# A change to a kernel

A Trainium2 kernel in raw Bass. Each change is traced through the code before it is run; then its result is given, and at the end why.

## The inputs

From the reference program:

~~~python
D_MODEL = 1024
BATCH = 1
SEQ = 512
DEPTH = 2
DEC_BATCH = 1
DEC_SEQ = 32
PAST_LEN = 256
CHUNK = 64
QBLK = 128
RBLK = 16
N_AB = (DEPTH + 1) // 2
N_CD = DEPTH // 2
A_HEADS = 4
A_DK = 128
A_DV = 128
B_HEADS = 4
B_DK = 64
B_DV = 128
B_GATE_RANK = 16
B_GATE_NORM = 16.0
C_HEADS = 8
C_HD = 64
D_HEADS = 8
D_KV_HEADS = 2
D_HD = 64
IDX_HEADS = 4
IDX_DIM = 64
IDX_TOPK_MAX = 256
IDX_SCALE = (IDX_DIM ** -0.5) * (IDX_HEADS ** -0.5)
FFN_HIDDEN = ((8 * D_MODEL // 3 + 255) // 256) * 256
AB_SIZES = (A_HEADS * A_DK, A_HEADS * A_DK, A_HEADS * A_DV, A_HEADS * A_DV,
            B_HEADS * B_DK, B_HEADS * B_DK, B_HEADS * B_DV, B_HEADS * B_DV, B_GATE_RANK)
AB_IN = sum(AB_SIZES)
AB_MIX = A_HEADS * A_DV + B_HEADS * B_DV
CD_SIZES = (C_HEADS * C_HD, C_HEADS * C_HD, C_HEADS * C_HD, C_HEADS,
            D_HEADS * D_HD, D_KV_HEADS * D_HD, D_KV_HEADS * D_HD, IDX_HEADS * IDX_DIM, IDX_DIM, IDX_HEADS)
CD_IN = sum(CD_SIZES)
F32 = jnp.float32
def setup_inputs(seed: int = 0) -> dict:
    key = jax.random.key(seed)
    ks = iter(jax.random.split(key, 32))
    def nrm(shape, scale=1.0, offset=0.0):
        return offset + scale * jax.random.normal(next(ks), shape, dtype=F32)
    return {
        'x_prompt': nrm((BATCH, SEQ, D_MODEL)),
        'x_sample': nrm((DEC_BATCH, DEC_SEQ, D_MODEL)),
        'state_hgrn': nrm((N_AB, DEC_BATCH, A_HEADS, A_DK, A_DV), 0.5),
        'state_gla': nrm((N_AB, DEC_BATCH, B_HEADS, B_DK, B_DV), 1.0),
        'cache_fox_k': nrm((N_CD, DEC_BATCH, PAST_LEN, C_HEADS, C_HD)),
        'cache_fox_v': nrm((N_CD, DEC_BATCH, PAST_LEN, C_HEADS, C_HD)),
        'cache_fox_logf': jax.nn.log_sigmoid(nrm((N_CD, DEC_BATCH, PAST_LEN, C_HEADS), 0.5, 2.0)),
        'cache_dsa_k': nrm((N_CD, DEC_BATCH, PAST_LEN, D_KV_HEADS, D_HD)),
        'cache_dsa_v': nrm((N_CD, DEC_BATCH, PAST_LEN, D_KV_HEADS, D_HD)),
        'cache_dsa_ik': nrm((N_CD, DEC_BATCH, PAST_LEN, IDX_DIM)),
        'norm_mix': nrm((DEPTH, D_MODEL), 0.05, 1.0),
        'norm_ffn': nrm((DEPTH, D_MODEL), 0.05, 1.0),
        'norm_final': nrm((D_MODEL,), 0.05, 1.0),
        'ab_w_in': nrm((N_AB, D_MODEL, AB_IN), D_MODEL ** -0.5),
        'ab_w_out': nrm((N_AB, AB_MIX, D_MODEL), AB_MIX ** -0.5),
        'hgrn_lb_logits': nrm((N_AB + 1, A_HEADS * A_DK), 0.5),
        'hgrn_gnorm': nrm((N_AB, A_DV), 0.05, 1.0),
        'gla_w_gk': nrm((N_AB, B_GATE_RANK, B_HEADS * B_DK), B_GATE_RANK ** -0.5),
        'gla_b_gk': nrm((N_AB, B_HEADS * B_DK), 0.1),
        'gla_gnorm': nrm((N_AB, B_DV), 0.05, 1.0),
        'cd_w_in': nrm((N_CD, D_MODEL, CD_IN), D_MODEL ** -0.5),
        'cd_w_out': nrm((N_CD, CD_MIX, D_MODEL), CD_MIX ** -0.5),
        'fox_f_bias': nrm((N_CD, C_HEADS), 0.1, 2.0),
        'ffn_w_in': nrm((DEPTH, D_MODEL, 2 * FFN_HIDDEN), D_MODEL ** -0.5),
        'ffn_w_out': nrm((DEPTH, FFN_HIDDEN, D_MODEL), FFN_HIDDEN ** -0.5),
    }
def setup_inputs(seed=0):
    import zlib
    import numpy as np
    out = dict(_drawn_inputs(seed))
    spreads = {}
    factors = {}
    for name, (base, spread) in spreads.items():
        noise = np.random.default_rng([zlib.crc32(name.encode()), seed]).standard_normal(out[name].shape)
        drawn = base * np.exp(spread * noise) if base else spread * noise
        out[name] = __import__('jax').numpy.asarray(drawn.astype(out[name].dtype))
    for name, factor in factors.items():
        out[name] = (out[name] * factor).astype(out[name].dtype)
    return out
~~~

## The kernel

This version passes the check below. Parts that the changes do not touch are left out, as marked.

~~~python
from contextlib import ExitStack
import concourse.bass as bass
from concourse import mybir
ALU = mybir.AluOpType
ACT = mybir.ActivationFunctionType
F32 = mybir.dt.float32
F32R = mybir.dt.float32r
BF16 = mybir.dt.bfloat16
U32 = mybir.dt.uint32
AX_X = mybir.AxisListType.X
P = 128
SLOTS = 4
# ... lines 13 to 15 left out
        self.eng, self.sem, self.n = eng, sem, 0
# ... lines 17 to 23 left out
def build(nc, I, O):
    D = I["x_prompt"].shape[2]
    TP = I["x_prompt"].shape[1]
    TS = I["x_sample"].shape[1]
    T = TP + TS
    KT = D // P
    NT = TP // P
    HALF = T // 2
    AH, ADK, ADV = I["state_hgrn"].shape[2:]
    BH, BDK, BDV = I["state_gla"].shape[2:]
    PAST, CH, HD = I["cache_fox_k"].shape[2:]
# ... lines 35 to 40 left out
    BLK = 32
    MID = BLK // 2 - 1
    NB = TP // BLK
# ... lines 44 to 70 left out
    OFG = DKV * HD + 4 * IDX + IDX + 4
    TBW = OFG + CH
# ... lines 73 to 78 left out
            plan.append(cols(w, k, 2, c0, n))
    units = [("b", t) for t in range(BH // 2)] + [("a", u) for u in range(AH)]
    NU = len(units)
    section(w_ab, AI, AH * ADV)
    C_LR = len(plan)
    plan.append(cols(w_ab, 0, KT, BLR, RANK))
    order = [0, "norm0", C_LR]
    c_key, c_query, c_gates = [], [], [[] for _ in units]
    def unit_chunk(chunks, c0):
        chunks.append(len(plan))
        order.append(len(plan))
        plan.append(cols(w_ab, 0, KT, c0, P))
    def plan_key(u):
        if u < NU:
            kind, i = units[u]
            if kind == "b":
                order.append(("gk", u))
# ... lines 96 to 102 left out
    C_BV = len(plan)
# ... lines 104 to 110 left out
        for e, c0 in enumerate([AG + i * P] if kind == "a" else [BG + 2 * i * P, BG + (2 * i + 1) * P]):
# ... lines 112 to 126 left out
    C_M1 = len(plan)
# ... lines 128 to 130 left out
    C_CK = [len(plan) + t for t in range(4)]
    for t in range(4):
        plan.append(cols(w_cd, 0, KT, CK + t * P, P))
    C_CQ = []
    for t in range(4):
        if t == 2:
            C_CV = len(plan)
# ... lines 138 to 147 left out
    for m in range(KT):
        ch = [(whole, (KT, P), slice(0, 4), w_cdo[0:4 * P, m * P:(m + 1) * P].rearrange("(k p) n -> p k n", p=P))]
        for g in range(2):
            r0 = 4 * P + g * 4 * HD
            ch.append((slice(g * HD, g * HD + HD), (KT, P), slice(4, 8),
                       w_cdo[r0:r0 + 4 * HD, m * P:(m + 1) * P].rearrange("(k p) n -> p k n", p=HD)))
# ... lines 154 to 158 left out
    use = [0] * SLOTS
    for c, ch in enumerate(plan):
        use[c % SLOTS] += 16 * len(ch)
        landed.append(use[c % SLOTS])
    order += [c for c in range(C_O0, C_END) if not (C_M1 < c < C_M1 + 4 or C_CV < c < C_CV + 4)]
    order.insert(order.index(C_M1) + 1, "norm")
    jof = {key: j for j, key in enumerate(order)}
    for c0 in (0, C_BV, C_M1, C_CV):
        for c in range(c0 + 1, c0 + 4):
            jof[c] = jof[c0]
    with ExitStack() as ctx:
        def sb(name, shape, dt=F32):
            return ctx.enter_context(nc.sbuf_tensor(name, shape, dt))
        sems = {}
        def sem(name):
            if name not in sems:
                sems[name] = ctx.enter_context(nc.semaphore(name))
            return sems[name]
        xT = sb("xT", [P, KT, T])
        xh, xl = sb("x_hi", [P, KT, T], F32R), sb("x_lo", [P, KT, T], F32R)
# ... lines 179 to 189 stand in the diff
        used = [0]
        def area(n):
# ... lines 192 to 194 left out
        raw_landed = [sem(f"raw_landed{s}") for s in range(SLOTS)]
        hi_done, lo_done, chunk_done = sem("hi_done"), sem("lo_done"), sem("chunk_done")
        job_done = sem("job_done")
        pair_free = [sem("pair_free0"), sem("pair_free1")]
        dve_s, act_s, pe_s, pool_s = sem("dve_s"), sem("act_s"), sem("pe_s"), sem("pool_s")
        s_par, s_const = sem("s_par"), sem("s_const")
# ... lines 201 to 206 stand in the diff
        o_hi, o_lo = sem("o_hi"), sem("o_lo")
        x_turned, y_turned, y_ready = sem("x_turned"), sem("y_turned"), sem("y_ready")
        s_out = sem("s_out")
        rows, prow = [], {}
        for names, src, n in [(("mix0", "mix1"), I["norm_mix"], 8), (("ffn0", "ffn1"), I["norm_ffn"], 8), (("final",), I["norm_final"], 8),
                              (("lb0", "lb1"), I["hgrn_lb_logits"], 4), (("ga",), I["hgrn_gnorm"], 1), (("gb",), I["gla_gnorm"], 1),
                              (("bgk",), I["gla_b_gk"], 2)]:
            at = sum(r[1] for r in rows)
            for j, name in enumerate(names):
                prow[name] = at + j * n
            src = src.rearrange("l (k p) -> (l k) p", p=P) if len(src.shape) == 2 else src.rearrange("(k p) -> k p", p=P)
            rows.append((src, n * len(names)))
        NPR = sum(r[1] for r in rows)
        def pc(name, k=0):
            return par[:, prow[name] + k:prow[name] + k + 1]
        eps_c = small[:, 0:1]
        X_COPIED = (3, 3, 3, 3, 4, 5, 6, 7)
        norm_names = ["mix0", "ffn0", "mix1", "ffn1", "final"]
        x_in = arena[:, 0:NT * D].rearrange("p (i d) -> p i d", i=NT)
        xs_in = arena[0:TS, NT * D:(NT + 1) * D]
        par_in = arena[0:NPR, 6000:6000 + P]
        NR = 4
# ... lines 229 to 231 left out
        rstd = sb("rstd", [P, T])[:, :]
        rcol = small[:, 44:44 + NT + 1]
# ... lines 234 to 245 left out
        def wait_freed(eng, c, it=0):
            eng.wait_ge(frees(c), jof[c] // 2 + 1 + 2 * it)
# ... lines 248 to 260 left out
        rst = area((NB + 1) * ADV).rearrange("p (n v) -> p n v", n=NB + 1)
# ... lines 262 to 264 left out
        m0_only = sb("m0_only", [P, BH * BDK + P + T // 2])[:, :]
        wgk = m0_only[0:RANK, 0:BH * BDK]
        matt = m0_only[:, BH * BDK:BH * BDK + P]
        smask = m0_only[:, BH * BDK + P:BH * BDK + P + T // 2].bitcast(BF16)
        cm = small[:, 1:25]
# ... lines 270 to 276 stand in the diff
        r_kt, r_ktm, r_att, r_attm, r_w, r_r, r_intra, r_o, r_ors, r_tm, r_ot, m0_out = (sem(n) for n in (
            "keys_turned", "keys_copied", "att_done", "att_masked", "update_done", "state_done", "intra_done", "o_done",
            "o_rstd", "o_normed", "o_turned", "m0_out"))
        rss = [small[:, 101 + 5 * e:106 + 5 * e] for e in range(2)]
# ... lines 281 to 327 left out
        SW = TBW - DKV * HD
        stage = x_area[:, PAST + 3 * T:PAST + 3 * T + (NT + 1) * SW].rearrange("p (i n) -> p i n", i=NT + 1)
        at = PAST + 3 * T + (NT + 1) * SW
# ... lines 331 to 337 left out
        s_m1in, s_m1c, c_turned, c_out, m1_out = (sem(n) for n in ("m1_in", "m1_const", "cache_turned", "cache_taken", "m1_out"))
        tb_out, i_turned, i_out, lf_biased, lf_abs, lf_ready, lf_turned, lf_out, cp_done = (sem(n) for n in (
            "tb_taken", "idx_turned", "idx_taken", "lf_biased", "lf_abs", "lf_ready", "lf_turned", "lf_taken", "cp_done"))
        sc_done, sc_relu, sc_acc, cv_out, k_turned, k_taken = (sem(n) for n in (
            "score_done", "score_relu", "score_added", "cv_taken", "k_turned", "k_taken"))
        at_m, at_l, at_mx, at_e, at_r, at_p, at_t, at_v, at_h, at_o = (sem(n) for n in (
            "att_masks", "att_logits", "att_max", "att_exp", "att_rec", "att_probs", "att_turned", "att_values",
# ... lines 345 to 350 stand in the diff
        NX = len(groups)
        NS = NX // 2
# ... lines 353 to 355 left out
        def _(sp):
            def load(c, it=0, at=None):
                if c >= SLOTS or not isinstance(it, int):
                    sp.wait_ge(lo_done, c - SLOTS + 1 + 4 * it)
                for parts, shape, sub, src in plan[c]:
                    v = raw[parts, c % SLOTS, 0:shape[0] * shape[1]].rearrange("p (k n) -> p k n", k=shape[0])
                    v = v[:, sub, :] if isinstance(sub, slice) else v[:, sub[0], sub[1]]
                    sp.dma_start(v, src if at is None else at).then_inc(raw_landed[c % SLOTS], 16)
# ... lines 364 to 374 left out
            for i in range(NT):
                sp.dma_start(x_in[:, i, :], I["x_prompt"][0, i * P:(i + 1) * P, :]).then_inc(x_landed[i], 16)
# ... lines 377 to 404 left out
        def _(pool):
# ... lines 406 to 456 left out
            for c in range(C_M1, C_O1 + LEAD):
                lo(c)
                if c - LEAD in C_CK + C_CQ:
# ... lines 460 to 462 left out
                    pool.tensor_tensor(tile, tile, rstd[:, :], ALU.mult).then_inc(k_scaled, 1)
# ... lines 464 to 468 left out
        def _(act):
            ch = Chain(act, act_s)
            def hi(c, it=0):
# ... lines 472 to 477 left out
                act.activation(wh[:, s, :], raw[:, s, :], ACT.Copy).then_inc(hi_done, 1)
            def first_x():
# ... lines 480 to 483 left out
                for k in (0, 2):
                    act.wait_ge(x_turned, k + 1)
                    act.activation(xT[:, k, 0:TP], ps[:, 4 + k, :], ACT.Copy).then_inc(xc_act, 1)
                act.wait_ge(s_part, 2)
                for k in range(KT):
                    if k in (0, 2):
                        act.wait_ge(xc_act, k // 2 + 1)
                    act.wait_ge(xc_dve, X_COPIED[k])
# ... lines 492 to 497 stand in the diff
                        act.wait_ge(s_acc, k - 2)
                    act.activation(acc if k == 0 else sq2[:, k % 2, :], xT[:, k, :], ACT.Square).then_inc(s_sq, 1)
                rms(0, 2)
                for k in range(KT):
                    act.wait_ge(s_nt, k + 1)
                    act.activation(xh[:, k, :], ntmp[:, k % NR, :], ACT.Copy).then_inc(s_nh, 1)
            def rms(n, b=6):
                act.wait_ge(s_ss, n + 1)
                act.wait_ge(s_const, 3)
                if n < 4:
                    ch.link(act.activation(two(rstd), ps[:, b:b + 2, 0:HALF], ACT.Ln, bias=eps_c, scale=1.0 / D))
                    act.activation(rstd, rstd, ACT.Exp, scale=-0.5).then_inc(s_rs, 1)
                if n in (0, 2, 4):
                    key = "norm" if n else "norm0"
                    for m, i0, i1 in token_tiles:
                        ins = act.activation(rcol[0:m, i0:i1], ps[0:m, b, HALF + i0:HALF + i1], ACT.Ln if n < 4 else ACT.Sqrt,
                                             bias=eps_c[0:m], scale=1.0 / D)
                    ins.then_inc(frees(key) if n < 4 else s_rt, 1)
                    if n == 4:
                        return
                    wait_freed(act, key)
                    for m, i0, i1 in token_tiles:
                        ins = act.activation(rcol[0:m, i0:i1], rcol[0:m, i0:i1], ACT.Exp, scale=-0.5)
                    ins.then_inc(s_rt, 1)
                    act.wait_ge(s_rt, n // 2 + 1)
            def next_x(n, c0, m):
                wait_freed(act, c0 + m)
                if n < 4:
                    act.activation(xh[:, m, :], xT[:, m, :], ACT.Copy, scale=pc(norm_names[n], m)).then_inc(s_nh, 1)
                if m >= 3:
                    act.wait_ge(s_acc, (KT - 1) * n + m - 2)
                act.activation(acc if m == 0 else sq2[:, m % 2, :], xT[:, m, :], ACT.Square).then_inc(s_sq, 1)
            def ffn_part(l, cb, itp, hx, n, last=False):
                with act.Fori(0, n // 2) as i:
                    it = itp + i
                    for k in range(4):
# ... lines 534 to 537 left out
                        else:
                            wait_freed(act, cb + k, it)
                            act.activation(oh[:, bass.ds(i * 2 + k // 2, 1), :], fh[:, k // 2:k // 2 + 1, :],
                                           ACT.Copy).then_inc(f_hi, 1)
# ... lines 542 to 560 left out
            def key_gates(u):
# ... lines 562 to 565 left out
                if kind == "a":
# ... lines 567 to 569 left out
                    act.activation(t2, t2, ACT.Ln).then_inc(u_act, 1)
                else:
                    act.wait_ge(gk_done, i + 1)
                    ch.link(act.activation(two(t1), pair(("gk", u)), ACT.Abs, bias=pc("bgk", i)))
                    ch.link(act.activation(t1, t1, ACT.Exp, scale=-1.0))
                    act.activation(t1, t1, ACT.Ln, bias=ones[:, 0:1]).then_inc(u_act, 1)
            def decays(u):
                kind, a0, d0 = units[u][0], UA[u], UD[u]
# ... lines 578 to 584 stand in the diff
            def query_gate(u):
                ahead(c_query[u])
                if units[u][0] == "a":
                    wait_done(act, c_query[u])
                    act.activation(two(t4), pair(c_query[u]), ACT.Sigmoid).then_inc(u_act, 1)
# ... lines 590 to 596 left out
            def turned_keys(u):
# ... lines 598 to 603 left out
                act.activation(ktm[0:TS, NT, :], ps[0:TS, 5, 2 * P:3 * P], ACT.Copy).then_inc(r_ktm, 1)
            def states(u):
                kind, i, hs, s0 = unit(u)
                act.wait_ge(state_final, 2 * (u + 1))
                for ko, kz, vc, hd in hs:
                    for out, n in (("p_", NB - 1), ("s_", NB)):
                        dst = O[out + "hgrn"][0, 0, hd] if kind == "a" else O[out + "gla"][0, 0, hd - AH]
                        act.dma_start(dst, rst[ko:ko + kz, n, :]).then_inc(m0_out, 16)
            def head_out(u, e):
# ... lines 613 to 621 left out
                for m, i0, i1 in token_tiles:
                    r = rss[e][0:m, i0:i1]
                    ins = act.activation(r, r, ACT.Sqrt, bias=eps_c[0:m], scale=1.0 / ADV)
                ins.then_inc(r_ors, 1)
            def head_hi(u, e):
# ... lines 627 to 644 stand in the diff
            act.activation(two(lrT), ps[0:RANK, jl:jl + 2, 0:HALF], ACT.Copy).then_inc(frees(C_LR), 1)
            key_gates(0)
            query_gate(0)
            decays(0)
            take_values(C_BV, AH * ADV)
# ... lines 650 to 672 left out
            def take(c, dst, scale=1.0):
                ahead(c)
                wait_done(act, c)
                act.activation(dst.rearrange("p (h t) -> p h t", h=2), pair(c), ACT.Copy, scale=scale).then_inc(frees(c), 1)
# ... lines 677 to 697 left out
            def attention(dsa):
# ... lines 699 to 707 left out
                def copy_turned(s):
# ... lines 709 to 714 left out
                    if tiles is None:
                        act.activation(pt[0][:, 0:2 * P], b[:, 0:2 * P], ACT.Copy)
                        act.activation(pt[0][0:TS, 2 * P:3 * P], b[0:TS, 2 * P:3 * P], ACT.Copy).then_inc(at_c[0], 1)
                    else:
                        n = tiles[-1][1] + tiles[-1][2]
                        act.activation(pt[0][:, 0:n], b[:, 0:n], ACT.Copy).then_inc(at_c[0], 1)
                def outputs(x):
# ... lines 722 to 724 left out
                    if pi < 4:
                        act.activation(oh[:, 4 * dsa + pi, 0:TP], b, ACT.Copy).then_inc(at_h, 1)
# ... lines 727 to 731 left out
                for s in range(NS + 1):
                    if s < NS:
                        copy_turned(s)
                    if 2 * s - 1 in pairs_end:
                        outputs(2 * s - 1)
# ... lines 737 to 749 stand in the diff
            act.wait_ge(lf_biased, 2)
            for n, (m, i0, i1) in enumerate(token_tiles):
                a_ = lf_a[0:m, i0:i1]
                ch.link(act.activation(a_, lf_z[0:m, i0:i1], ACT.Abs))
                ch.link(act.activation(a_, a_, ACT.Exp, scale=-1.0))
# ... lines 755 to 760 left out
            for r, parts in enumerate([[(0, 0, P, iqT[:, 0]), (1, 0, P, iqT[:, 1])], [(0, 0, IDX, ikT), (1, IDX, P, ikT)]]):
                act.wait_ge(i_turned, r + 1)
                if r == 1:
                    act.wait_ge(lf_turned, 1)
                    for n0, b, o, m in ((0, 4, 2 * P, 2 * P), (2 * P, 6, 2 * P, 2 * P), (TP + PAST, 5, 2 * P + TS, TS)):
                        act.activation(lf[:, n0:n0 + m], ps[0:CH, b, o:o + m], ACT.Copy).then_inc(lf_out, 1)
                for n, p0, p1, dst in parts:
                    for b, n0, n1 in split:
                        act.activation(dst[p0:p1, n0:n1], ps[p0:p1, 4 + 2 * n + b, 0:n1 - n0], ACT.Copy).then_inc(i_out, 1)
# ... lines 770 to 774 left out
            take(C_CQ[0], qT[:, 0], 1.0 / 8.0)
            relus(2)
            take(C_CQ[1], qT[:, 1], 1.0 / 8.0)
            relus(3)
            for c in range(C_CV, C_CV + 4):
# ... lines 780 to 787 stand in the diff
            out_tm("fox_v", cv)
            take(C_CQ[2], qT[:, 2], 1.0 / 8.0)
            take(C_CQ[3], qT[:, 3], 1.0 / 8.0)
            act.wait_ge(m1_out, 16 * 8)
            take_keys(k_out, CH * HD, 0)
# ... lines 793 to 810 left out
        def _(pe):
# ... lines 812 to 815 left out
            def job(c, xs, it=0, n=KT, M=P, ready=None, ks=None, begin=True, end=True):
                if begin:
                    pe.wait_ge(lo_done, c + 1 + 4 * it)
                    wait_pair(jof[c], 2 * it)
                s, b = c % SLOTS, 2 * (jof[c] % 2)
                ks = ks or list(range(n))
                for k in ks:
                    if ready is not None:
                        ready(k)
                    for a, (w, x) in enumerate(PASSES):
                        for h in range(2):
                            mm = pe.matmul(ps[0:M, b + h, 0:HALF], w[:, s, k * M:(k + 1) * M],
                                           xs[x][:, k, h * HALF:(h + 1) * HALF],
                                           start=(begin and k == ks[0] and a == 0), stop=(end and k == ks[-1] and a == 2))
                if end:
                    mm.then_inc(chunk_done, 1)
            pe.wait_ge(s_const, 3)
            for _ in range(36):
                pe.matmul(ps[:, 3, 0:P], ident[:, :], ident[:, :], start=True, stop=True)
            for i in range(NT):
                pe.wait_ge(x_landed[i], 16)
                for k in range(KT - 1):
                    mm = pe.transpose(ps[:, (4 + k) % 8, i * P:(i + 1) * P], x_in[:, i, k * P:(k + 1) * P], ident[:, :])
                    if i == NT - 1:
                        mm.then_inc(x_turned, 1)
            pe.wait_ge(s_par, 16 * len(rows))
            pe.transpose(ps[:, 3, 2 * P:2 * P + NPR], par_in[0:NPR, :], ident[0:NPR, 0:NPR]).then_inc(s_part, 1)
            pe.wait_ge(x_landed[NT], 16)
            pe.wait_ge(s_part, 2)
            for k in range(KT):
                mm = pe.transpose(ps[:, 3, k * TS:(k + 1) * TS], xs_in[:, k * P:(k + 1) * P], ident[0:TS, 0:TS])
            mm.then_inc(x_turned, 1)
            def turn_last_x():
                pe.wait_ge(xc_dve, 3)
# ... lines 850 to 852 left out
            def first_section():
                bank_free = [(xc_act, 1), (xc_dve, 1), (xc_act, 2), (xc_dve, 2), (xc_dve, 4)]
                for q in range(KT // 2):
                    pe.wait_ge(hi_done, q + 1)
                    for kk in range(2):
                        k = 2 * q + kk
                        pe.wait_ge(raw_lo, k + 1)
                        for a, (w, x) in enumerate(PASSES):
                            if a == 2 and kk == 0:
                                pe.wait_ge(lo_done, q + 1)
                            for i in range(NT + 1):
                                if k == 0 and a == 0:
                                    pe.wait_ge(*bank_free[i])
                                out = ps[:, 4 + i, :] if i < NT else ps[0:TS, 2 * (jof[0] % 2), :]
                                mm = pe.matmul(out, (oh, ol)[x][:, k, i * P:min(T, (i + 1) * P)], w[:, q, kk * 512:(kk + 1) * 512],
                                               start=(k == 0 and a == 0), stop=(k == KT - 1 and a == 2))
                        if k == 0:
                            turn_last_x()
                        if k == 4:
                            pe.wait_ge(xc_dve, 7)
                            norm(0, 2)
                    mm.then_inc(chunk_done, 1)
            def norm(n, b=6):
                pe.wait_ge(s_acc, (KT - 1) * (n + 1))
                if n < 4:
                    for h in range(2):
                        mm = pe.matmul(ps[:, b + h, 0:HALF], ones[:, :], acc[:, h * HALF:(h + 1) * HALF], start=True, stop=True)
                if n in (0, 2, 4):
                    for i in range(NT + 1):
                        m = P if i < NT else TS
                        mm = pe.matmul(ps[0:m, b, HALF + i:HALF + i + 1], acc[:, i * P:i * P + m], ones[:, 0:1],
                                       start=True, stop=True)
                mm.then_inc(s_ss, 1)
            def xready(n):
                return lambda k: pe.wait_ge(s_nl, KT * n + k + 1)
            def turn_caches():
                pe.wait_ge(s_const, 2)
# ... lines 890 to 900 left out
            def ffn_part(l, cb, itp, hx, n, first=False, last=False):
# ... lines 902 to 912 left out
                with pe.Fori(0, 2) as i:
                    for k in range(4):
                        job(cb + 2 * n + k, (oh, ol), itp + i, n=n, ready=lambda k: pe.wait_ge(f_lo, FT * l + hx + k + 1))
            def ffn(l):
                for part in range(2):
                    ffn_part(l, C_F[l], part * 6, part * PART, PART, part == 0)
                ffn_part(l, C_F[l] + 48, 0, 2 * PART, FT - 2 * PART, last=True)
# ... lines 920 to 925 stand in the diff
                    pe.wait_ge(lo_done, c0 + q + 1)
                    s = (c0 + q) % SLOTS
                    for kk in range(2):
# ... lines 929 to 939 stand in the diff
            def key_jobs(u):
                kind, i, hs, s0 = unit(u)
                if kind == "b":
                    j = jof["gk", u]
                    wait_pair(j)
                    wait_freed(pe, C_LR)
# ... lines 946 to 950 left out
            def at(b, n0, n1):
# ... lines 952 to 960 left out
            def turn_and_score(u):
                pe.wait_ge(u_dve, UD[u + 1])
                if u > 0:
                    pe.wait_ge(r_r, (NB + 1) * u)
                else:
                    pe.wait_ge(s_val, NT + 2)
                for t in range(NT + 1):
                    n = P if t < NT else TS
                    b, o = (4, t * P) if t < 2 else (5, (t - 2) * P)
# ... lines 970 to 975 stand in the diff
                    wait_pair(jof["score", u])
                    scores(u, 1, 2 * (jof["score", u] % 2))
# ... lines 978 to 983 left out
            def updates(u):
                wait_freed(pe, C_BV)
# ... lines 986 to 991 left out
            def outputs(u):
                kind, i, hs, s0 = unit(u)
                base = (NB + 1) * u
                pe.wait_ge(r_r, base + NB - 3)
                update(u, NB, ps[:, 4, 0:P]).then_inc(r_w, 1)
                pe.wait_ge(r_r, base + NB)
                for e, (ko, kz, vc, hd) in enumerate(hs):
                    ob = obank(e)
                    if e:
                        wait_freed(pe, ("score", u))
                        pe.wait_ge(r_r, base + NB + 1)
# ... lines 1003 to 1080 left out
            def attention(dsa):
# ... lines 1082 to 1092 left out
                def masks(x):
# ... lines 1094 to 1097 left out
                    if tiles is None:
                        for k, t, e, _, _, _, o in heads_of(x):
                            if dsa:
                                mm = pe.matmul(L[o:o + 32, 0:KS], identb[0:TS, 0:TS], mb[4][0:TS, :], start=True, stop=False,
                                               skip_group_check=True, tile_position=(0, o))
                            else:
                                pe.matmul(L[o:o + 32, 0:KS], sel[0:96, k, 0:TS], cp[0:96, TP:W], start=True, stop=False,
                                          skip_group_check=True, tile_position=(0, o))
                                mm = pe.matmul(L[o:o + 32, PAST:KS], identb[0:TS, 0:TS], caus[0:TS, 0:TS], start=False, stop=False,
                                               skip_group_check=True, tile_position=(0, o))
# ... lines 1108 to 1115 left out
                def logits(s):
# ... lines 1117 to 1119 left out
                    if tiles is None:
                        for x in pair_x:
                            L = ps[:, x % 6, :]
                            for k, t, e, ks_, kc_, _, o in heads_of(x):
# ... lines 1124 to 1126 left out
                                mm = pe.matmul(L[o:o + 32, PAST:KS], q[:, TP:T], ks_[:, TP:T], start=False, stop=True,
                                               skip_group_check=True, tile_position=(e * HD, o))
# ... lines 1129 to 1189 left out
            def turn_keys(src, base):
                for i in range(NT + 1):
# ... lines 1192 to 1194 left out
                    for t in range(len(src)):
                        mm = pe.transpose(ps[0:n, 4 + i % 4, t * P:(t + 1) * P], src[t][:, i * P:i * P + n], ident[:, :])
                    mm.then_inc(k_turned, 1)
            X1 = (xh, xl)
            pe.wait_ge(c_out, 5)
            def mixer_norm():
# ... lines 1201 to 1208 stand in the diff
            turn_idx([(4 * IDX, IDX), (3 * IDX, P)])
            pe.wait_ge(lf_ready, 2)
            for i in range(NT + 1):
                n = P if i < NT else TS
                b, o = (4 + i // 2 * 2, (2 + i % 2) * P) if i < NT else (5, 2 * P + TS)
                mm = pe.transpose(ps[0:CH, b, o:o + n], lft[0:n, i, :], ident[0:n, 0:n])
            mm.then_inc(lf_turned, 1)
            job(C_CK[2], X1)
            scores(0)
            job(C_CK[3], X1)
            scores(1)
            job(C_CQ[0], X1)
            scores(2)
            job(C_CQ[1], X1)
# ... lines 1223 to 1229 stand in the diff
            turn_keys([kT[:, t, :] for t in range(4)], 0)
            wait_freed(pe, C_CQ[3])
            wait_freed(pe, C_CQ[2])
# ... lines 1233 to 1266 left out
        def _(dve):
            ch = Chain(dve, dve_s)
            def add_square(n, m):
                dve.wait_ge(s_sq, KT * n + m + 1)
                if m > 1:
                    dve.wait_ge(s_acc, (KT - 1) * n + m - 1)
                dve.tensor_tensor(acc, acc, sq2[:, m % 2, :], ALU.add).then_inc(s_acc, 1)
            def first_copy(k):
                dve.wait_ge(x_turned, k + 1 if k < KT - 1 else KT + 1)
                dve.tensor_copy(xT[:, k, 0:TP], ps[:, (4 + k) % 8, :]).then_inc(xc_dve, 1)
            def first_lo(k):
                dve.wait_ge(raw_hi, k + 1)
                dve.scalar_tensor_tensor(out=ol[:, k, :], in0=xT[:, k, :], scalar=pc("mix0", k), in1=oh[:, k, :].bitcast(F32),
                                         op0=ALU.mult, op1=ALU.subtract).then_inc(raw_lo, 1)
            first_copy(1)
            first_copy(3)
            dve.wait_ge(s_part, 1)
            dve.tensor_copy(par[:, 0:NPR], ps[:, 3, 2 * P:2 * P + NPR]).then_inc(s_part, 1)
            dve.wait_ge(x_turned, KT)
            dve.tensor_copy(xT[:, :, TP:T], ps[:, 3, 0:KT * TS].rearrange("p (k t) -> p k t", k=KT)).then_inc(xc_dve, 1)
# ... lines 1287 to 1298 left out
            def first_norm():
                def lo_part(k):
                    dve.wait_ge(s_nh, k + 1)
                    dve.tensor_tensor(xl[:, k, :], ntmp[:, k % NR, :], xh[:, k, :].bitcast(F32), ALU.subtract).then_inc(s_nl, 1)
                dve.wait_ge(s_rs, 1)
                for k in range(KT):
                    if k >= NR:
                        dve.wait_ge(s_nl, k - NR + 1)
                    dve.scalar_tensor_tensor(out=ntmp[:, k % NR, :], in0=xT[:, k, :], scalar=pc("mix0", k), in1=rstd[:, :],
                                             op0=ALU.mult, op1=ALU.mult).then_inc(s_nt, 1)
# ... lines 1309 to 1311 left out
            def add_back(n, c0):
                def rest(m):
                    if n < 4:
                        dve.wait_ge(s_nh, KT * n + m + 1)
                        dve.scalar_tensor_tensor(out=xl[:, m, :], in0=xT[:, m, :], scalar=pc(norm_names[n], m),
                                                 in1=xh[:, m, :].bitcast(F32), op0=ALU.mult, op1=ALU.subtract).then_inc(s_nl, 1)
# ... lines 1318 to 1414 left out
            def queries(u):
                r, cq = u % 2, c_query[u]
                wait_done(dve, cq)
                if units[u][0] == "a":
# ... lines 1419 to 1421 left out
                    dve.tensor_tensor(qp[:, r, :], qp[:, r, :], t3, ALU.mult).then_inc(q_decayed, 1)
                    dve.wait_ge(q_decayed, units[u][1] + 1)
                else:
                    dve.scalar_tensor_tensor(out=two(qp[:, r, :]), in0=pair(cq), scalar=BDK ** -0.5, in1=two(t3),
                                             op0=ALU.mult, op1=ALU.mult).then_inc(frees(cq), 1)
# ... lines 1427 to 1429 left out
            def out_gate(u, e):
                c = c_gates[u][e]
                dve.wait_ge(gate_sig, heads_before[u] + e + 1)
                dve.tensor_tensor(two(gate[:, e, :]), two(gate[:, e, :]), pair(c), ALU.mult).then_inc(frees(c), 1)
# ... lines 1434 to 1444 left out
            def states(u):
                for n in range(NB):
                    dve.wait_ge(r_w, NW * u + min(n + 1, 4))
                    w = ps[:, 4 + n % 4, n // 4 * P:(n // 4 + 1) * P]
                    if n == 0:
                        dve.tensor_copy(rst[:, 0, :], w).then_inc(r_r, 1)
                    else:
                        dve.wait_ge(r_r, (NB + 1) * u + n)
                        dve.scalar_tensor_tensor(out=rst[:, n, :], in0=rst[:, n - 1, :], scalar=ex[u % 2][:, n:n + 1], in1=w,
                                                 op0=ALU.mult, op1=ALU.add).then_inc(r_r, 1)
            def final_states(u):
                dve.wait_ge(r_w, NW * u + 5)
                dve.scalar_tensor_tensor(out=rst[:, NB, :], in0=unit(u)[3], scalar=ex[u % 2][:, NB:NB + 1], in1=ps[:, 4, 0:P],
# ... lines 1458 to 1464 stand in the diff
                dve.wait_ge(r_w, NW * (u + 1))
                for m, i0, i1 in token_tiles:
# ... lines 1467 to 1473 left out
                dve.tensor_tensor(ktm[:, 0:NT, :], by_value(ps[:, ob, :]), r, ALU.mult).then_inc(r_tm, 1)
                dve.tensor_scalar(ktm[0:TS, NT, :], ps[0:TS, ob + 1, 0:P], rss[e][0:TS, NT:NT + 1], None, ALU.mult).then_inc(r_tm, 1)
# ... lines 1476 to 1487 left out
            def head_lo(u, e):
# ... lines 1489 to 1492 left out
                dve.tensor_tensor(ol[:, hd, :], osb, oh[:, hd, :].bitcast(F32), ALU.subtract).then_inc(o_lo, 1)
# ... lines 1494 to 1703 left out
def kernel(**inputs):
# ... lines 1705 to 1709 left out
    for name in _INS:
        a = np.ascontiguousarray(inputs[name])
        arrays[f"in_{name}"] = a
        I[name] = nc.dram_tensor(f"in_{name}", a.shape, mybir.dt.from_np(a.dtype), kind="ExternalInput").ap()
# ... lines 1714 to 1725 left out
~~~

## The check

Each version is built for the chip and then run in the instruction-level simulator with its race detector on. The run must end, and the outputs must be finite and agree with the reference within bounds. A version can fail by a data race, a semaphore race, a deadlock, NaN or inf, wrong values, a read of memory that it has not written, or a refusal by the build. The simulator fills memory that was never written with NaN and refuses most reads of bytes that still belong to an earlier tile.

## Change 1, to the kernel above

~~~diff
--- before.py
+++ after.py
@@ -179,11 +179,14 @@
         oh, ol = sb("o_hi", [P, KT, T], F32R), sb("o_lo", [P, KT, T], F32R)
         raw = sb("w_raw", [P, SLOTS, EW])
         wh, wl = sb("w_hi", [P, SLOTS, EW], F32R), sb("w_lo", [P, SLOTS, EW], F32R)
+        rest_sb = oh[0:TS, 0, 0:512]
+        rows2 = ol[:, KT - 1, 0:KT * 2 * TS].rearrange("p (k t) -> p k t", k=KT)
+        ident_r = sb("ident_r", [TS, TS], F32R)
         ident = sb("ident", [P, P])
         identb = sb("identb", [P, P], BF16)
         ones = sb("ones", [P, P])
-        par = sb("par", [P, 64])
-        small = sb("small", [P, 128])
+        par = sb("par", [P, 52])
+        small = sb("small", [P, 112])
         AR = 17408
         arena = sb("arena", [P, AR])
         ps = ctx.enter_context(nc.psum_tensor("ps", [P, 8, 512], F32))
@@ -201,6 +204,7 @@
         x_landed = [sem(f"x_landed{i}") for i in range(NT + 1)]
         xc_act, xc_dve, raw_hi, raw_lo = sem("x_copied_act"), sem("x_copied_dve"), sem("raw_x_hi"), sem("raw_x_lo")
         s_part = sem("s_part")
+        rest_copied, rest_added, rows_paired = sem("rest_copied"), sem("rest_added"), sem("rows_paired")
         s_sq, s_ss, s_rs, s_nt, s_nh, s_nl = (sem(n) for n in ("sq_done", "ss_done", "rstd_done", "norm_done", "norm_hi", "norm_lo"))
         f_sig, f_mul, f_hi, f_lo = sem("f_sig"), sem("f_mul"), sem("f_hi"), sem("f_lo")
         s_acc, s_rt, x_scaled, k_scaled = sem("squares_added"), sem("rcol_done"), sem("x_scaled"), sem("k_scaled")
@@ -270,7 +274,7 @@
         lb, oml = small[:, 25:29], small[:, 29:33]
         tail_, ee = small[:, 33:33 + NB + 1], small[:, 50:50 + NB + 1]
         ex = [small[:, 67 + 17 * r:84 + 17 * r] for r in range(2)]
-        tx = sb("tx", [P, 2, NB + 1])
+        tx = sb("tx", [P, 2, 2])
         s_m0in, s_m0c, gk_done, u_act, u_dve = (sem(n) for n in ("m0_in", "m0_const", "gk_done", "unit_act", "unit_dve"))
         s_val, s_lb, gate_sig, q_decayed, state_final, att_parts = (sem(n) for n in (
             "val_done", "lb_done", "gate_sig", "q_decayed", "state_final", "att_parts"))
@@ -345,6 +349,7 @@
             "att_hi", "att_lo"))
         at_c = [sem("att_copied0"), sem("att_copied1")]
         N_M0_OUT = sum(2 * (1 if kind == "a" else 2) for kind, _ in units)
+        SECTIONS = [C_BV, C_M1, C_CV]
         groups = [(2 * t + e, tiles) for t in range(4)
                   for tiles in ([(0, 0, P), (1, P, 2 * P)], [(2, 0, 3 * P)], [(3, 0, 4 * P)]) for e in range(2)]
         groups += [(w, None) for w in range(2)]
@@ -492,6 +497,10 @@
                     act.activation(oh[:, k, :], xT[:, k, :], ACT.Copy, scale=pc("mix0", k)).then_inc(raw_hi, 1)
                     if k % 2 == 0:
                         hi(k // 2)
+            def pair_rows(n):
+                act.wait_ge(s_nl, KT * (n + 1))
+                for x, at in ((xh, 0), (xl, TS)):
+                    act.activation(rows2[:, :, at:at + TS], x[:, :, TP:T], ACT.Copy).then_inc(rows_paired, 1)
             def first_norm():
                 for k in range(KT):
                     if k >= 3:
@@ -578,7 +587,7 @@
                 scale = 1.0 if kind == "a" else 1.0 / 16.0
                 act.wait_ge(u_dve, d0 + PRE[kind] + 5)
                 act.activation(ex[u % 2], ee, ACT.Exp, scale=scale).then_inc(u_act, 1)
-                act.activation(tx[:, u % 2, :], tail_, ACT.Exp, scale=scale).then_inc(u_act, 1)
+                act.activation(tx[:, u % 2, :], tail_[:, NB - 1:NB + 1], ACT.Exp, scale=scale).then_inc(u_act, 1)
                 act.activation(t3, t2, ACT.Exp, scale=scale).then_inc(u_act, 1)
                 act.wait_ge(u_act, a0 + (5 if kind == "a" else 4))
                 act.activation(t2, t2, ACT.Exp, scale=-scale).then_inc(u_act, 1)
@@ -627,18 +636,29 @@
                 h = heads_before[u] + e
                 wait_freed(act, ("turn", u, e))
                 act.activation(oh[:, unit(u)[2][e][3], :], osb, ACT.Copy).then_inc(o_hi, 1)
+            def copy_rest(c0, N):
+                act.activation(rest_sb[:, 0:N], ps[TS:2 * TS, 2 * (jof[c0] % 2), 0:N], ACT.Copy).then_inc(rest_copied, 1)
+            def wait_rest(c0):
+                act.wait_ge(rest_added, SECTIONS.index(c0) + 1)
             def take_values(c0, v0, rows=None):
                 for c in range(c0, c0 + 4):
                     ahead(c)
                 wait_done(act, c0 + 3)
                 for i in range(NT):
+                    if i == 2 and c0 in SECTIONS:
+                        copy_rest(c0, 512)
                     act.activation(val[:, i, v0:v0 + 512], ps[:, 4 + i, :], ACT.Copy, scale=rows[:, i:i + 1] if rows is not None else 1.0)\
                        .then_inc(s_val, 1)
+                if c0 in SECTIONS:
+                    wait_rest(c0)
                 act.activation(val[0:TS, NT, v0:v0 + 512], ps[0:TS, 2 * (jof[c0] % 2), :], ACT.Copy,
                                scale=rows[0:TS, NT:NT + 1] if rows is not None else 1.0).then_inc(frees(c0), 1)
             act.wait_ge(s_lb, 2)
             act.activation(cm[:, 4:12], cm[:, 4:12], ACT.Exp).then_inc(s_lb, 1)
+            act.wait_ge(s_const, 3)
+            act.activation(ident_r[:, :], ident[0:TS, 0:TS], ACT.Copy).then_inc(rest_copied, 1)
             take_values(0, 0, rcol)
+            pair_rows(0)
             ahead(C_LR)
             wait_done(act, C_LR)
             jl = 2 * (jof[C_LR] % 2)
@@ -737,13 +757,17 @@
                     if s + 2 < NS:
                         exps(2 * s + 4)
                         exps(2 * s + 5)
+            pair_rows(2)
             hp[0] = C_M1 + LEAD
             for c in range(C_M1, C_M1 + 4):
                 ahead(c)
             rms(2, 2 * (jof["norm"] % 2))
             wait_done(act, C_M1 + 3)
-            for i in [NT] + list(range(NT)):
+            copy_rest(C_M1, TBW)
+            for i in range(NT + 1):
                 m, b = (P, 4 + i) if i < NT else (TS, 2 * (jof[C_M1] % 2))
+                if i == NT:
+                    wait_rest(C_M1)
                 act.activation(dv[0:m, i, :], ps[0:m, b, 0:P], ACT.Copy, scale=rcol[0:m, i:i + 1])
                 act.activation(stage[0:m, i, :], ps[0:m, b, P:TBW], ACT.Copy, scale=rcol[0:m, i:i + 1]).then_inc(tb_out if i < NT else frees(C_M1), 1)
             ahead(C_CK[0])
@@ -780,8 +804,11 @@
                 ahead(c)
             wait_done(act, C_CV + 3)
             act.wait_ge(sc_acc, 16)
+            copy_rest(C_CV, CH * HD)
             for i in range(NT + 1):
                 m, b = (P, 4 + i) if i < NT else (TS, 2 * (jof[C_CV] % 2))
+                if i == NT:
+                    wait_rest(C_CV)
                 act.activation(cv[0:m, i, :], ps[0:m, b, :], ACT.Copy, scale=rcol[0:m, i:i + 1]).then_inc(cv_out if i < NT else frees(C_CV), 1)
             act.wait_ge(cv_out, NT)
             act.wait_ge(frees(C_CV), jof[C_CV] // 2 + 1)
@@ -920,6 +947,19 @@
             def out_projection(c0, ready, m0=0):
                 for m in range(m0, KT):
                     job(c0 + m, (oh, ol), ready=ready)
+            def add_rest(c0, N):
+                def run(k):
+                    if k == 4:
+                        n = SECTIONS.index(c0) + 1
+                        pe.wait_ge(rest_copied, n + 1)
+                        pe.matmul(ps[0:TS, 2 * (jof[c0] % 2), 0:N], ident_r[:, :], rest_sb[:, 0:N], start=False, stop=True,
+                                  skip_group_check=True).then_inc(rest_added, 1)
+                return run
+            def both_ready(f, g):
+                def run(k):
+                    f(k)
+                    g(k)
+                return run
             def tm_section(c0, N, ready=None, between=None):
                 wait_pair(jof[c0])
                 for q in range(KT // 2):
@@ -929,11 +969,16 @@
                         k = 2 * q + kk
                         if ready is not None:
                             ready(k)
-                        for i in range(NT + 1):
-                            out = ps[:, 4 + i, 0:N] if i < NT else ps[0:TS, 2 * (jof[c0] % 2), 0:N]
+                        for i in range(NT):
                             for a, (w, x) in enumerate(PASSES):
-                                mm = pe.matmul(out, (xh, xl)[x][:, k, i * P:min(T, (i + 1) * P)], w[:, s, kk * N:(kk + 1) * N],
-                                               start=(k == 0 and a == 0), stop=(k == KT - 1 and a == 2))
+                                pe.matmul(ps[:, 4 + i, 0:N], (xh, xl)[x][:, k, i * P:(i + 1) * P], w[:, s, kk * N:(kk + 1) * N],
+                                          start=(k == 0 and a == 0), stop=(k == KT - 1 and a == 2))
+                    if q == 0:
+                        pe.wait_ge(rows_paired, 4 if c0 >= C_M1 else 2)
+                    for kk in range(2):
+                        for w in (wh, wl):
+                            mm = pe.matmul(ps[0:2 * TS, 2 * (jof[c0] % 2), 0:N], rows2[:, 2 * q + kk, :], w[:, s, kk * N:(kk + 1) * N],
+                                           start=(q + kk == 0 and w is wh), stop=(2 * q + kk == KT - 1 and w is wl))
                     mm.then_inc(chunk_done, 1)
                     if q == 0 and between is not None:
                         between()
@@ -970,6 +1015,7 @@
                     mm = pe.transpose(ps[0:n, b, o:o + P], kp[:, u % 2, t * P:t * P + n], ident[:, :])
                 mm.then_inc(r_kt, 1)
                 if u == 0:
+                    add_rest(C_BV, BH * BDV)(4)
                     pe.wait_ge(s_val, 2 * NT)
                 scores(u, 0, 6)
                 if last(u):
@@ -1201,8 +1247,9 @@
                 wait_pair(jof["norm"])
                 norm(2, 2 * (jof["norm"] % 2))
             tm_section(C_M1, TBW, ready=xready(2), between=mixer_norm)
-            job(C_CK[0], X1)
+            job(C_CK[0], X1, ready=add_rest(C_M1, TBW))
             pe.wait_ge(tb_out, NT)
+            wait_freed(pe, C_M1)
             turn_idx([(0, P), (P, P)])
             job(C_CK[1], X1)
             pe.wait_ge(i_out, 4)
@@ -1223,7 +1270,7 @@
             scores(3)
             pe.wait_ge(sc_relu, 16)
             tm_section(C_CV, CH * HD)
-            job(C_CQ[2], X1)
+            job(C_CQ[2], X1, ready=add_rest(C_CV, CH * HD))
             job(C_CQ[3], X1)
             pe.wait_ge(cv_out, NT)
             pe.wait_ge(k_scaled, 4)
@@ -1458,7 +1505,7 @@
                                          op0=ALU.mult, op1=ALU.add).then_inc(r_r, 1)
                 dve.wait_ge(r_r, (NB + 1) * (u + 1))
                 for n in (NB - 1, NB):
-                    dve.tensor_scalar(rst[:, n, :], rst[:, n, :], tx[:, u % 2, n:n + 1], None, ALU.mult).then_inc(state_final, 1)
+                    dve.tensor_scalar(rst[:, n, :], rst[:, n, :], tx[:, u % 2, n - NB + 1:n - NB + 2], None, ALU.mult).then_inc(state_final, 1)
             def head_norm(u, e):
                 h, ob = heads_before[u] + e, obank(e)
                 dve.wait_ge(r_ors, h + 1)
~~~

### Trace

1. The diff in order.
- Buffers: `rest_sb` is `oh[0:TS, 0, 0:512]`, `rows2` is `ol[:, KT-1, 0:512]` viewed as 8 by 64, `ident_r` is new, and `par` and `small` shrink.
- Semaphores: `rest_copied`, `rest_added` and `rows_paired` are new.
- `tx` shrinks to two columns; `SECTIONS` lists `C_BV`, `C_M1`, `C_CV`.
- ACT: `pair_rows`, a narrower `tx` activation, `copy_rest`, `wait_rest`, a changed `take_values`, and the `ident_r` fill.
- ACT takes of `C_M1` and `C_CV`: `copy_rest` is added. The sample row is taken after `wait_rest`, and for `C_M1` it moves from first to last.
- PE: `add_rest`, unused `both_ready`, and a `tm_section` whose sample rows use 64 stationary columns.
- PE calls: `add_rest` runs in `turn_and_score(0)`, in `job(C_CK[0])` and in `job(C_CQ[2])`; `wait_freed(pe, C_M1)` is added.
- DVE: the `tx` index in `final_states` changes.

2. Shrunken tables. The rows of `par` are 16 + 16 + 8 + 8 + 1 + 1 + 2 = 52, which is the new width. In `small`, the last printed slice is `106 + 5 * e` at e = 1, so 106:111, inside 112. With NB = 16, `tx` receives `tail_[:, 15:17]` and is read at `n - NB + 1`, so n = 15 gives 0 and n = 16 gives 1. The same two values are read. SBUF growth is 128 bytes for `ident_r`, against savings of 48 + 64 + 120. These close.

3. Arithmetic. Is the sample result the same? Rows 0:32 of the bank gather xh·wh + xh·wl. Rows 32:64 gather xl·wh + xl·wl. The identity matmul adds the second set onto the first with `start=False`. By the Trainium skill's PSUM page, a matmul without the first flag adds where the written bit is set, and the section's own matmuls set those columns. The extra xl·wl term is tiny. The width of 460 for `TBW` (128 + 256 + 64 + 4 + 8) fits both the bank and `rest_sb`. This closes.

4. Writers of `rows2`. Could `pair_rows(0)` overwrite raw `ol` under the first section? It follows `take_values(0, 0, rcol)`, which has `wait_done(act, c0 + 3)`, so those matmuls have completed. For layer 1, `act.wait_ge(s_nl, KT * (n + 1))` with n = 2 waits for 24, so every `xl` of mix1 exists. Each came from an output job after the FFN reads of `ol`. The PE waits for `rows_paired` at 2 or 4, matching two increments per call. Aliases in left-out lines cannot be judged; the printed lines close this.

5. Counts of the new semaphores. `rest_copied` gets 1 from `ident_r`, then one per section: 2, 3, 4. `add_rest` waits for n + 1 with n = 1, 2, 3. `rest_added` goes 1, 2, 3 and `wait_rest` asks for index + 1. Levels agree; whether each increment can be reached is a separate matter.

6. `C_BV`. In `turn_and_score(0)` the PE waits `s_val` at NT + 2 = 6. Section 0 supplies 4, and `C_BV` supplies 2 before `copy_rest`, which sits at i = 2. ACT therefore does not have to pass `wait_rest` first. The PE then adds, ACT frees the pair, and the PE's later wait for 2·NT = 8 can be met. Jobs issued between this section and the add are in left-out lines, so nothing further is claimed here.

7. `C_M1`. Which pair does `job(C_CK[0], X1, ready=add_rest(C_M1, TBW))` use? The order list drops `C_M1 < c < C_M1 + 4` and inserts "norm" by `order.insert(order.index(C_M1) + 1, "norm")`. `tm_section` consumes KT // 2 = 4 chunks, `C_M1` to `C_M1 + 3`. `C_CK` starts at the `len(plan)` that follows, and the PE calls `job(C_CK[0])` directly after the section. The order therefore reads `C_M1`, "norm", `C_CK[0]`. With J = `jof[C_M1]`, "norm" is J + 1 and `C_CK[0]` is J + 2. Banks are `2 * (jof % 2)`, so `C_CK[0]` has the same pair as the section's sample rows.

8. The wait at the head of that job. `job` has, under `if begin:`, `pe.wait_ge(lo_done, ...)` and then `wait_pair(jof[c], 2 * it)`, before the loop over k. `ready(k)` calls `add_rest` only inside that loop, and acts only at k == 4. The body of `wait_pair` is left out. Its role follows from `pair_free` and from `wait_freed`, where freeing key c means count `jof[c] // 2 + 1`: job J + 2 needs job J freed, a count of J // 2 + 1 on that parity.

9. Who supplies that count? It is `frees(C_M1)`, incremented by the ACT loop's `.then_inc(tb_out if i < NT else frees(C_M1), 1)` at i = NT. Before the change the loop was `[NT] + list(range(NT))` with no wait on the PE, so it came freely. Now i = NT is last and is preceded by `wait_rest(C_M1)`, which waits `rest_added` at 2. The only increment to 2 is the matmul in `add_rest(C_M1, TBW)`, at k == 4 of `job(C_CK[0])`.

10. Can something else break the circle? The "norm" slot frees parity J + 1 only, through `rms(2, ...)`. `rest_added` stands at 1 after `C_BV`, and the `C_CV` add is later in the PE's stream. ACT instructions behind `wait_rest` cannot pass it, since the skill describes ACT's queue as strict FIFO, and the PE's later jobs sit behind its own wait. The added `wait_freed(pe, C_M1)` comes after the job. So the PE waits for ACT's release and ACT waits for the PE's add. Even were `wait_pair` not to block, k = 0 with `start=True` would overwrite rows 0:32 of that same bank before the add.

11. `C_CV`, for completeness. The next key is `C_CQ[2]`, at `jof[C_CV] + 1`, on the other pair. Its `wait_pair` concerns an earlier job, so `add_rest` can run while the section's pair is still held, and ACT's release follows. The same arrangement is sound there; the inserted "norm" is what changes the parity for `C_M1`.

12. Partition moves. `copy_rest` reads PSUM partitions 32:64 and writes SBUF partitions 0:32. Both start on quadrant boundaries and dim 0 steps one row, so no printed rule is broken.

13. Weighing. Spaces, counts and arithmetic hold on the printed lines. The circle at `C_M1` is met on every schedule: PE stops at `wait_pair` for `C_CK[0]` and ACT at `wait_rest(C_M1)`. The one reservation is the unprinted body of `wait_pair`. The forecast is a run that stops in a deadlock in layer 1's first token-major section.

Verdict before the run: it deadlocks (chance of passing: 4 in 100).

### Result

The version deadlocked.

~~~text
DeadlockException: Deadlock detected!
simulate(): machine quiescent with 54 timeline(s) still parked — deadlock:
  core 0 I-11639: parked on SemWait { wait: SyncWait { sync_type: semaphore, id: 108, ant_name: Some("pair_free0"), wait_mode: sem_ge_imm, wait_value: Some(57), wait_reg: None }, receive_overhead_ns: 11 }
  core 0 I-1782: parked on SemWait { wait: SyncWait { sync_type: semaphore, id: 127, ant_name: Some("rest_added"), wait_mode: sem_ge_imm, wait_value: Some(2), wait_reg: None }, receive_overhead_ns: 8 }
  core 0 I-394: parked on SemWait { wait: SyncWait { sync_type: semaphore, id: 105, ant_name: Some("lo_done"), wait_mode: sem_ge_imm, wait_value: Some(112), wait_reg: None }, receive_overhead_ns: 0 }
  core 0 I-6687: parked on SemWait { wait: SyncWait { sync_type: semaphore, id: 108, ant_name: Some("pair_free0"), wait_mode: sem_ge_imm, wait_value: Some(57), wait_reg: None }, receive_overhead_ns: 29 }
[cut]
~~~

## Trying a fix

Steps 7 to 10 found it: `pair_free0` at 57 is the wait of `job(C_CK[0])`, `rest_added` at 2 is `wait_rest(C_M1)`. The add must precede that job. The sample take must also precede the last `tb_out`, since left-out readers likely wait only for that.

~~~diff
--- before.py
+++ after.py
@@ -765,5 +765,5 @@
             wait_done(act, C_M1 + 3)
             copy_rest(C_M1, TBW)
-            for i in range(NT + 1):
+            for i in list(range(NT - 1)) + [NT, NT - 1]:
                 m, b = (P, 4 + i) if i < NT else (TS, 2 * (jof[C_M1] % 2))
                 if i == NT:
@@ -1248,5 +1248,6 @@
                 norm(2, 2 * (jof["norm"] % 2))
             tm_section(C_M1, TBW, ready=xready(2), between=mixer_norm)
-            job(C_CK[0], X1, ready=add_rest(C_M1, TBW))
+            add_rest(C_M1, TBW)(4)
+            job(C_CK[0], X1)
             pe.wait_ge(tb_out, NT)
             wait_freed(pe, C_M1)
~~~

The add now needs only `rest_copied` at 3, which ACT supplies after the section's last chunk, so `rest_added` reaches 2 and ACT frees the pair before `job(C_CK[0])` needs it. The sample row is taken before the fourth `tb_out`, so a wait at NT covers it as before. The counts stay unchanged. What remains is a hidden alias or race on `rest_sb` or `rows2` around `C_CV`, in left-out lines; it weighs less than the closed circle. Chance of passing: 80 in 100.

The patched version passed the check.

The run confirms that an add ahead of `job(C_CK[0])` cures the circle; the patched version was not run on a chip. The cause's "must also precede the last `tb_out`" guesses at left-out readers. No run tested that hunk alone, so its need is unproven, and it may add more order than needed. `C_CV` needs no such mend.

## Why change 1 failed

The rule is in the code: a job may start on a PSUM pair only after the previous job on that pair has been released. Work that this release waits for must therefore come before the next job on the pair. Before the change these lines were protected because no release waited for an add inside a later job.

A chip would hang too (not run): the code's waits can never be met, and the Trainium skill lists an unsatisfiable set of semaphore waits as a hang cause.

The trace in hindsight. The forecast of the deadlock was right. Steps 7 to 9 decided it, and they hold. Step 8 rested on the left-out body of `wait_pair`; the parked wait on `pair_free0` settles that it blocks. The overwrite in step 10 was conditional and was not met. Step 6 left open the jobs between the `C_BV` section and its add; ACT being parked at 2 shows that the first add was reached. Step 11's `C_CV` is settled by the patched version, which leaves that arrangement as it was and runs to the end.

To carry over. When a buffer's release is made to wait for work placed inside a later job, find which buffer that job must acquire before the work runs, counting every slot inserted between the two in the rotation.
